# Scheduling of the background gate-row and up-weight-sum generators across the retention and mLSTM heads

A Trainium2 kernel in Tile, reviewed for correctness before it was run.

## The reference

~~~python
import jax, jax.numpy as jnp
from jax import lax
import numpy as np
D_MODEL = 1024
BATCH = 1
SEQ = 1024
DEPTH = 1
DEC_BATCH = 8
DEC_SEQ = 8
PAST_LEN = 8192
PAGE_SIZE = 128
HEAD_DIM = 128
N_RET_HEADS = 4
N_ML_HEADS = 4
RET_W = N_RET_HEADS * HEAD_DIM
ML_W = N_ML_HEADS * HEAD_DIM
MIX_W = RET_W + ML_W
IN_COLS = 4 * RET_W + 4 * ML_W + 2 * N_ML_HEADS
D_FF = 2816
CONV_W = 3
CHUNK = 128
ROPE_BASE = 10000.0
EPS = 1e-6
M_INIT = -1e30
kernel_name = "retnet_mlstm_parallel_heads_convffn_step"
def rmsnorm(x, g):
    xf = x.astype(jnp.float32)
    y = xf * lax.rsqrt(jnp.mean(xf * xf, axis=-1, keepdims=True) + EPS)
    return (y * g.astype(jnp.float32)).astype(x.dtype)
def head_groupnorm(h, g):
    mu = jnp.mean(h, axis=-1, keepdims=True)
    var = jnp.mean(jnp.square(h - mu), axis=-1, keepdims=True)
    y = (h - mu) * lax.rsqrt(var + EPS)
    B, L, H, D = h.shape
    return y.reshape(B, L, H * D) * g.astype(jnp.float32)
def rotary(x, pos):
    D = x.shape[-1]
    freqs = ROPE_BASE ** (-jnp.arange(0, D, 2, dtype=jnp.float32) / D)
    ang = pos.astype(jnp.float32)[:, None] * freqs[None, :]
    cos = jnp.cos(ang)[None, :, None, :]
    sin = jnp.sin(ang)[None, :, None, :]
    x1, x2 = x[..., : D // 2], x[..., D // 2:]
    return jnp.concatenate([x1 * cos - x2 * sin, x1 * sin + x2 * cos], axis=-1)
def to_chunks(x, c):
    B, L, H = x.shape[:3]
    x = x.reshape((B, L // c, c, H) + x.shape[3:])
    return jnp.swapaxes(jnp.moveaxis(x, 1, 0), 2, 3)
def from_chunks(x):
    nc, B, H, c, D = x.shape
    x = jnp.moveaxis(jnp.swapaxes(x, 2, 3), 0, 1)
    return x.reshape(B, nc * c, H, D)
def retention_chunked(q, k, v, S0):
    L = q.shape[1]
    H = q.shape[2]
    c = min(CHUNK, L)
    lg = jnp.log(1.0 - 2.0 ** (-5.0 - jnp.arange(H, dtype=jnp.float32)))
    idx = jnp.arange(c)
    causal = idx[:, None] >= idx[None, :]
    expo = (idx[:, None] - idx[None, :]).astype(jnp.float32)[None] * lg[:, None, None]
    dmat = jnp.where(causal[None], jnp.exp(jnp.where(causal[None], expo, 0.0)), 0.0)
    xi = jnp.exp((idx + 1).astype(jnp.float32)[None, :] * lg[:, None])
    zeta = jnp.exp((c - 1 - idx).astype(jnp.float32)[None, :] * lg[:, None])
    chunk_decay = jnp.exp(c * lg)
    def step(S, inp):
        qc, kc, vc = inp
        scores = jnp.einsum('bhnd,bhmd->bhnm', qc, kc) * dmat[None]
        out = (jnp.einsum('bhnm,bhmv->bhnv', scores, vc)
               + jnp.einsum('bhnd,bhdv->bhnv', qc, S) * xi[None, :, :, None])
        S_new = (S * chunk_decay[None, :, None, None]
                 + jnp.einsum('bhmd,bhmv->bhdv', kc * zeta[None, :, :, None], vc))
        return S_new, out
    S_fin, outs = lax.scan(step, S0, (to_chunks(q, c), to_chunks(k, c), to_chunks(v, c)))
    return from_chunks(outs), S_fin
def mlstm_chunked(q, k, v, ig, fg, C0, n0, m0):
    L = q.shape[1]
    c = min(CHUNK, L)
    logf = jax.nn.log_sigmoid(fg)
    idx = jnp.arange(c)
    causal = idx[:, None] >= idx[None, :]
    ig_c = jnp.moveaxis(ig.reshape(ig.shape[0], L // c, c, ig.shape[2]), 1, 0).swapaxes(2, 3)
    lf_c = jnp.moveaxis(logf.reshape(logf.shape[0], L // c, c, logf.shape[2]), 1, 0).swapaxes(2, 3)
    def step(carry, inp):
        C, n, m = carry
        qc, kc, vc, ic, lfc = inp
        b = jnp.cumsum(lfc, axis=-1)
        logw = b[..., :, None] - b[..., None, :] + ic[..., None, :]
        logw = jnp.where(causal, logw, -jnp.inf)
        m_t = jnp.maximum(b + m[..., None], jnp.max(logw, axis=-1))
        w = jnp.exp(logw - m_t[..., None])
        inter = jnp.exp(b + m[..., None] - m_t)
        s = jnp.einsum('bhtd,bhsd->bhts', qc, kc) * w
        num = (jnp.einsum('bhts,bhsv->bhtv', s, vc)
               + inter[..., None] * jnp.einsum('bhvd,bhtd->bhtv', C, qc))
        den_dot = jnp.sum(s, axis=-1) + inter * jnp.einsum('bhd,bhtd->bht', n, qc)
        den = jnp.maximum(jnp.abs(den_dot), jnp.exp(-m_t))
        h = num / den[..., None]
        m_new = m_t[..., -1]
        wl = jnp.exp(b[..., -1:] - b + ic - m_new[..., None])
        decay = jnp.exp(b[..., -1] + m - m_new)
        C_new = decay[..., None, None] * C + jnp.einsum('bhsv,bhsd->bhvd', vc * wl[..., None], kc)
        n_new = decay[..., None] * n + jnp.einsum('bhs,bhsd->bhd', wl, kc)
        return (C_new, n_new, m_new), h
    (C_f, n_f, m_f), outs = lax.scan(
        step, (C0, n0, m0),
        (to_chunks(q, c), to_chunks(k, c), to_chunks(v, c), ig_c, lf_c))
    return from_chunks(outs), C_f, n_f, m_f
def decoder_layer(x, pos, S_ret, C, n, m, conv_buf,
                  pre_mix_g, w_in, b_g, ret_g, ml_g, w_out, post_mix_g,
                  pre_ffn_g, w_up, conv_w, conv_b, w_down, post_ffn_g):
    B, L, _ = x.shape
    f32 = jnp.float32
    h = rmsnorm(x, pre_mix_g)
    proj = (h @ w_in).astype(f32)
    o = 0
    def take(width):
        nonlocal o
        seg = proj[..., o:o + width]
        o += width
        return seg
    q_r = take(RET_W).reshape(B, L, N_RET_HEADS, HEAD_DIM)
    k_r = take(RET_W).reshape(B, L, N_RET_HEADS, HEAD_DIM)
    v_r = take(RET_W).reshape(B, L, N_RET_HEADS, HEAD_DIM)
    g_r = take(RET_W)
    q_m = take(ML_W).reshape(B, L, N_ML_HEADS, HEAD_DIM)
    k_m = take(ML_W).reshape(B, L, N_ML_HEADS, HEAD_DIM)
    v_m = take(ML_W).reshape(B, L, N_ML_HEADS, HEAD_DIM)
    o_m = take(ML_W)
    gates = take(2 * N_ML_HEADS) + b_g.astype(f32)
    i_pre, f_pre = gates[..., :N_ML_HEADS], gates[..., N_ML_HEADS:]
    scale = HEAD_DIM ** -0.5
    q_r = rotary(q_r, pos)
    k_r = rotary(k_r, pos) * scale
    ret_out, S_new = retention_chunked(q_r, k_r, v_r, S_ret.astype(f32))
    ret_y = head_groupnorm(ret_out, ret_g) * jax.nn.silu(g_r)
    ml_out, C_new, n_new, m_new = mlstm_chunked(
        q_m, k_m * scale, v_m, i_pre, f_pre,
        C.astype(f32), n.astype(f32), m.astype(f32))
    ml_y = head_groupnorm(ml_out, ml_g) * jax.nn.sigmoid(o_m)
    mix = jnp.concatenate([ret_y, ml_y], axis=-1).astype(x.dtype) @ w_out
    x = x + rmsnorm(mix, post_mix_g)
    h2 = rmsnorm(x, pre_ffn_g)
    up = h2 @ w_up
    padded = jnp.concatenate([conv_buf.astype(up.dtype), up], axis=1)
    conv = sum(padded[:, j:j + L] * conv_w[j] for j in range(CONV_W)) + conv_b
    new_buf = padded[:, L:]
    gate, val = conv[..., :D_FF], conv[..., D_FF:]
    ffn = (jax.nn.gelu(gate.astype(f32), approximate=True) * val.astype(f32)).astype(x.dtype) @ w_down
    x = x + rmsnorm(ffn, post_ffn_g)
    return x, S_new, C_new, n_new, m_new, new_buf
def setup_inputs(seed: int = 0) -> dict:
    key = jax.random.key(seed)
    ks = jax.random.split(key, 24)
    f32 = jnp.float32
    nrm = lambda k, shape, s: jax.random.normal(k, shape, f32) * s
    gain = lambda k, shape: 1.0 + 0.05 * jax.random.normal(k, shape, f32)
    f_bias = jnp.linspace(3.0, 6.0, N_ML_HEADS, dtype=f32)
    b_gates = jnp.concatenate([
        nrm(ks[0], (DEPTH, N_ML_HEADS), 0.01),
        f_bias[None] + nrm(ks[1], (DEPTH, N_ML_HEADS), 0.01)], axis=-1)
    return {
        "x_prompt": nrm(ks[2], (BATCH, SEQ, D_MODEL), 1.0),
        "x_sample": nrm(ks[3], (DEC_BATCH, DEC_SEQ, D_MODEL), 1.0),
        "state_ret": nrm(ks[4], (DEPTH, DEC_BATCH, N_RET_HEADS, HEAD_DIM, HEAD_DIM), 0.1),
        "state_mlstm_C": nrm(ks[5], (DEPTH, DEC_BATCH, N_ML_HEADS, HEAD_DIM, HEAD_DIM), 0.1),
        "state_mlstm_n": nrm(ks[6], (DEPTH, DEC_BATCH, N_ML_HEADS, HEAD_DIM), 0.1),
        "state_mlstm_m": nrm(ks[7], (DEPTH, DEC_BATCH, N_ML_HEADS), 1.0),
        "cache_ffn_conv": nrm(ks[8], (DEPTH, DEC_BATCH, CONV_W - 1, 2 * D_FF), 1.0),
        "pre_mix_gain": gain(ks[9], (DEPTH, D_MODEL)),
        "w_in": nrm(ks[10], (DEPTH, D_MODEL, IN_COLS), D_MODEL ** -0.5),
        "b_gates": b_gates,
        "ret_head_gain": gain(ks[11], (DEPTH, RET_W)),
        "mlstm_head_gain": gain(ks[12], (DEPTH, ML_W)),
        "w_out": nrm(ks[13], (DEPTH, MIX_W, D_MODEL), MIX_W ** -0.5),
        "post_mix_gain": gain(ks[14], (DEPTH, D_MODEL)),
        "pre_ffn_gain": gain(ks[15], (DEPTH, D_MODEL)),
        "w_up": nrm(ks[16], (DEPTH, D_MODEL, 2 * D_FF), D_MODEL ** -0.5),
        "conv_w": nrm(ks[17], (DEPTH, CONV_W, 2 * D_FF), CONV_W ** -0.5),
        "conv_b": nrm(ks[18], (DEPTH, 2 * D_FF), 0.02),
        "w_down": nrm(ks[19], (DEPTH, D_FF, D_MODEL), D_FF ** -0.5),
        "post_ffn_gain": gain(ks[20], (DEPTH, D_MODEL)),
    }
def reference(x_prompt, x_sample, state_ret, state_mlstm_C, state_mlstm_n, state_mlstm_m,
              cache_ffn_conv, pre_mix_gain, w_in, b_gates, ret_head_gain, mlstm_head_gain,
              w_out, post_mix_gain, pre_ffn_gain, w_up, conv_w, conv_b, w_down, post_ffn_gain):
    f32 = jnp.float32
    Bp, Lp, _ = x_prompt.shape
    Ls = x_sample.shape[1]
    pos_p = jnp.arange(Lp, dtype=jnp.int32)
    pos_s = PAST_LEN + jnp.arange(Ls, dtype=jnp.int32)
    yp, ys = x_prompt, x_sample
    out_Sp, out_Ss, out_Cp, out_Cs = [], [], [], []
    out_np, out_ns, out_mp, out_ms, out_bp, out_bs = [], [], [], [], [], []
    for l in range(DEPTH):
        params = (pre_mix_gain[l], w_in[l], b_gates[l], ret_head_gain[l], mlstm_head_gain[l],
                  w_out[l], post_mix_gain[l], pre_ffn_gain[l], w_up[l], conv_w[l], conv_b[l],
                  w_down[l], post_ffn_gain[l])
        S0 = jnp.zeros((Bp, N_RET_HEADS, HEAD_DIM, HEAD_DIM), f32)
        C0 = jnp.zeros((Bp, N_ML_HEADS, HEAD_DIM, HEAD_DIM), f32)
        n0 = jnp.zeros((Bp, N_ML_HEADS, HEAD_DIM), f32)
        m0 = jnp.full((Bp, N_ML_HEADS), M_INIT, f32)
        buf0 = jnp.zeros((Bp, CONV_W - 1, 2 * D_FF), x_prompt.dtype)
        yp, Sp, Cp, np_, mp, bp = decoder_layer(yp, pos_p, S0, C0, n0, m0, buf0, *params)
        ys, Ss, Cs, ns, ms, bs = decoder_layer(ys, pos_s, state_ret[l], state_mlstm_C[l],
                                               state_mlstm_n[l], state_mlstm_m[l],
                                               cache_ffn_conv[l], *params)
        out_Sp.append(Sp); out_Ss.append(Ss)
        out_Cp.append(Cp); out_Cs.append(Cs)
        out_np.append(np_); out_ns.append(ns)
        out_mp.append(mp); out_ms.append(ms)
        out_bp.append(bp); out_bs.append(bs)
    return (yp, ys,
            jnp.stack(out_Sp), jnp.stack(out_Ss),
            jnp.stack(out_Cp), jnp.stack(out_Cs),
            jnp.stack(out_np), jnp.stack(out_ns),
            jnp.stack(out_mp), jnp.stack(out_ms),
            jnp.stack(out_bp), jnp.stack(out_bs))
_drawn_inputs = setup_inputs
def setup_inputs(seed=0):
    import zlib
    import numpy as np
    out = dict(_drawn_inputs(seed))
    spreads = {}
    factors = {'conv_b': 3.383}
    for name, (base, spread) in spreads.items():
        noise = np.random.default_rng([zlib.crc32(name.encode()), seed]).standard_normal(out[name].shape)
        drawn = base * np.exp(spread * noise) if base else spread * noise
        out[name] = __import__('jax').numpy.asarray(drawn.astype(out[name].dtype))
    for name, factor in factors.items():
        out[name] = (out[name] * factor).astype(out[name].dtype)
    return out
~~~

## The kernel before

This version passed the check below.

Parts that the change does not touch are left out, as marked.

~~~python
import math
from contextlib import ExitStack, nullcontext
import numpy as np
import concourse.bass as bass
import concourse.tile as tile
from concourse import mybir
from concourse._compat import with_exitstack
F32 = mybir.dt.float32
F32R = mybir.dt.float32r
BF16 = mybir.dt.bfloat16
AF = mybir.ActivationFunctionType
ALU = mybir.AluOpType
P = 128
D = 1024
KT = D // P
LP = 1024
NB = 8
LS = 8
TS = NB * LS
T = LP + TS
CH = 128
NCH = LP // CH
Q = T // 4
BLK = tuple((Q * i, Q) for i in range(4))
PAST = 8192
NH = 4
DFF = 2816
JT = DFF // P
EPS = 1e-6
NEG = -1e30
SCALE = P ** -0.5
KH = JT // 2
HB = 2 * Q
PLAIN = 2
LG = [math.log1p(-(2.0 ** (-5 - h))) for h in range(NH)]
V_PREMIX, V_POSTMIX, V_PREFFN, V_POSTFFN, V_HEAD = 0, 8, 16, 24, 32
V_CW, V_CB, V_BG = 40, 40 + 132, 40 + 176
V_N = V_BG + 2
C_ID, C_BLK, C_RM, C_RMS = 0, 128, 136, 136 + 512
C_ZE, C_XI, C_XI2 = C_RMS + 256, C_RMS + 264, C_RMS + 300
C_N = C_XI2 + 36
X_NEG, X_NEGS, X_SEL = 0, 128, 192
X_N = 192 + 1024
def _tables():
    c = np.zeros((P, C_N), np.float64)
    c[:, C_ID:C_ID + P] = np.eye(P)
    i = np.arange(P)
    s = np.arange(TS)
    up = i[:, None] <= i[None, :]
    same = s[:, None] // LS == s[None, :] // LS
    ups = same & (s[:, None] <= s[None, :])
    for h in range(NH):
        lg = LG[h]
        c[:, C_RM + h * P:C_RM + (h + 1) * P] = np.where(up, SCALE * np.exp(-(i[:, None] + 1) * lg), 0.0)
        c[:TS, C_RMS + h * TS:C_RMS + (h + 1) * TS] = np.where(
            ups, SCALE * np.exp(-(s[:, None] % LS + 1) * lg), 0.0)
        c[:, C_ZE + h] = SCALE * np.exp((CH - 1 - i) * lg)
        c[:TS, C_ZE + NH + h] = SCALE * np.exp((LS - 1 - s % LS) * lg)
        xi = np.ones((P, 9))
        xi[:, :8] = np.exp((i + 1) * lg)[:, None]
        xi[:TS, 8] = np.exp((s % LS + 1) * lg)
        c[:, C_XI + h * 9:C_XI + h * 9 + 9] = xi
        c[:, C_XI2 + h * 9:C_XI2 + h * 9 + 9] = xi * xi
    c[:TS, C_BLK:C_BLK + NB] = s[:, None] // LS == np.arange(NB)[None, :]
    x = np.zeros((P, X_N), np.float64)
    x[:, X_NEG:X_NEG + P] = np.where(up, 0.0, NEG)
    x[:, X_NEGS:X_NEGS + TS] = NEG
    x[:TS, X_NEGS:X_NEGS + TS] = np.where(ups, 0.0, NEG)
    for h in range(NH):
        for j in range(2):
            c0 = X_SEL + (j * NH + h) * P
            x[[64 * j + h, 64 * j + 32 + h], c0:c0 + P] = 1.0
    pos = np.concatenate([np.arange(LP), np.tile(PAST + np.arange(LS), NB)]).astype(np.float32)
    e = -np.arange(0, P, 2) / P
    fr = np.power(10000.0, e).astype(np.float32)
    ang = (pos[None, :] * fr[:, None]).astype(np.float32).astype(np.float64)
    rot = np.concatenate([
        np.concatenate([np.cos(ang), np.cos(ang)], 0),
        np.concatenate([-np.sin(ang), np.sin(ang)], 0)], 1)
    return c.astype(np.float32), x.astype(np.float32), rot.astype(np.float32)
@with_exitstack
def hybrid_layer_kernel(ctx: ExitStack, tc: tile.TileContext, a: dict, o: dict):
    nc = tc.nc
    PSUM = bass.MemoryType.PSUM
    pool = lambda name, **k: ctx.enter_context(tc.tile_pool(name=name, **k))
    def log_exp_tables(after=None):
        with tc.issue_after(after.ins) if after else nullcontext():
            nc.scalar.preload_act_table_set("natural_log_exp_and_others")
    log_exp_tables()
    last = {}
    cp = pool("cp", bufs=1)
    bigp = pool("bigp", bufs=1)
    wp = pool("wp", bufs=2)
    dr = pool("dr", bufs=1, space=bass.MemoryType.DRAM)
    def slot(i, name, dt=F32R):
        return (bigp if i < 8 else fp).tile([P, 4, 2 * Q], dt, tag=f"x{i}", bufs=1, name=name)
    def quadrants(name, th):
        return [tuple(slot(4 * th + 2 * kh + i, f"{name}{'hl'[i]}_{th}{kh}") for i in range(2)) for kh in range(2)]
    def qcols(b):
        return slice(Q * (b % 2), Q * (b % 2) + Q)
    def flat(name, i, **k):
        t = bigp.tile([P, KT * Q], F32, tag=f"f{i}", name=f"{name}{i}")
        return t.rearrange("p (k n) -> p k n", **k) if k else t
    def bank(p, cols, name, rows=P, dt=F32):
        t = p.tile([P, 512], dt, tag="bank", name=name)
        return t[:rows, :cols]
    def stage_w(src, name):
        st = wp.tile([P, 2 * HB], F32, tag="wst", name=f"st_{name}")[:, :D]
        nc.sync.dma_start(st, src)
        return st
    def split_w(st, name, p=None, tag="w"):
        p = p or wp
        hi = p.tile([P, D], F32R, tag=tag + "hi", name=f"wh_{name}")
        lo = p.tile([P, D], F32R, tag=tag + "lo", name=f"wl_{name}")
        return split_to(st, hi, lo)
    def split_to(x, hi, lo, eng=nc.vector, after=None):
        act, dve = after or (None, None)
        with tc.issue_after(act.ins) if act else nullcontext():
            nc.scalar.activation(hi, x, AF.Copy)
        with tc.issue_after(dve.ins) if dve and eng is nc.vector else nullcontext():
            eng.tensor_tensor(lo, x, hi.bitcast(F32), ALU.subtract)
        return hi, lo
    def load_w(src, name, p=None, tag="w"):
        return split_w(stage_w(src, name), name, p, tag)
    def dense(ps, w, x, b):
        hi, lo = w
        for k in range(KT):
            ws = slice(k * P, (k + 1) * P)
            xh, xl = (t[:, k % 4, qcols(b)] for t in x[b // 2][k // 4])
            nc.tensor.matmul(ps, hi[:, ws], xh, start=k == 0, stop=False)
            nc.tensor.matmul(ps, hi[:, ws], xl, start=False, stop=False)
            nc.tensor.matmul(ps, lo[:, ws], xh, start=False, stop=k == KT - 1)
    def rstd_small(out, v, w, name, shape):
        l = w.tile(shape, F32, tag="rs_l", name=f"l_{name}")
        nc.scalar.activation(l, v, AF.Ln)
        r = w.tile(shape, F32, tag="rs_r", name=f"r_{name}")
        last["exp"] = nc.scalar.activation(r, l, AF.Exp, scale=-0.5)
        t = w.tile(shape, F32, tag="rs_t", name=f"t_{name}")
        nc.scalar.activation(t, r, AF.Square)
        nc.vector.scalar_tensor_tensor(t, t, -0.5, v, ALU.mult, ALU.mult)
        nc.vector.scalar_tensor_tensor(out, t, 1.5, r, ALU.add, ALU.mult)
    vec = cp.tile([P, V_N], F32, name="vec")
    ones = cp.tile([P, P], F32, name="ones")
    nc.gpsimd.memset(ones, 1.0)
    eps = cp.tile([P, 1], F32, name="eps")
    nc.gpsimd.memset(eps, EPS)
    def rstd_block(ssq, out, l, r, name, after=None):
        n = out.shape[1]
        ps = bank(psB, n, f"ssqb_{name}")
        with tc.issue_after(after.ins) if after else nullcontext():
            for i, x in enumerate(ssq if type(ssq) is list else [ssq]):
                nc.tensor.matmul(ps, ones, x, start=i == 0, stop=type(ssq) is not list or i == len(ssq) - 1)
        nc.vector.tensor_scalar(out, ps, 1.0 / D, EPS, ALU.mult, ALU.add)
        nc.scalar.activation(l, ps, AF.Ln, scale=1.0 / D, bias=eps)
        nc.scalar.activation(r, l, AF.Exp, scale=-0.5)
        nc.scalar.activation(l, r, AF.Square)
        nc.vector.scalar_tensor_tensor(l, l, -0.5, out, ALU.mult, ALU.mult)
        nc.vector.scalar_tensor_tensor(out, l, 1.5, r, ALU.add, ALU.mult)
    def gain_split(x, gain, ops, b):
        for k in range(KT):
            g = vec[:, gain + k:gain + k + 1]
            hi, lo = (t[:, k % 4, qcols(b)] for t in ops[k // 4])
            nc.scalar.activation(hi, x[:, k, :], AF.Copy, scale=g)
            nc.vector.scalar_tensor_tensor(lo, x[:, k, :], g, hi.bitcast(F32), ALU.mult, ALU.subtract)
    def square_sum(x, acc, sq):
        for k in range(KT):
            o_ = sq[k % 2] if k else acc
            if k:
# ... lines 169 to 177 left out
    psA = mixctx.enter_context(tc.tile_pool(name="psA", bufs=2, space=PSUM))
    psB = mixctx.enter_context(tc.tile_pool(name="psB", bufs=6, space=PSUM))
    mpool = lambda name, **k: mixctx.enter_context(tc.tile_pool(name=name, **k))
    mp = mpool("mp", bufs=1)
    cst = mp.tile([P, C_RM], F32, name="cst")
    tab = mp.tile([P, 3 * D], F32, name="tab")
    rc = lambda c, n, rows=P: tab[:rows, 2 * T + c - C_RM:2 * T + c - C_RM + n]
    rb = mp.tile([P, T], F32, name="rb")
    ident = cst[:, C_ID:C_ID + P]
    tokp = mpool("tokp", bufs=5)
    m2 = mpool("m2", bufs=2)
    def tok(name, rows=P, dt=F32):
        return tokp.tile([P, T], dt, tag="tok", name=name)[:rows, :]
# ... lines 191 to 209 left out
    sums = [m2.tile([P, NB, 129], F32, tag=t, bufs=1, name=f"sums_{t}").rearrange("p s v -> p (s v)") for t in ("vx", "sb")]
    sqs = [m2.tile([P, Q], F32, tag="sw", name=f"sq{i}") for i in range(2)]
# ... lines 212 to 218 left out
    rcol = mp.tile([P, 9], F32, name="rcol")
# ... lines 220 to 231 left out
    idb = mp.tile([P, P], BF16, name="idb")
    negb = mp.tile([P, P], BF16, name="negb")
    vts = [mp.tile([P, 2, 129], F32, name=f"vts{i}") for i in range(3)]
    negsb = mp.tile([P, TS], BF16, name="negsb")
    qx = mp.tile([P, NB * (TS + LS)], F32, name="qx")
    nc.gpsimd.memset(qx, 0.0)
    qown = qx.rearrange("p (s t) -> p s t", s=NB)[:, :, :LS]
    sel = mp.tile([100, 2, NH, P], F32R, name="sel")
    gates = []
    def gate_proj():
        xst = m2.tile([P, X_SEL], F32, tag="vx", bufs=1, name="xst")
        nc.sync.dma_start(xst, a["cx"][:, :X_SEL])
        xsel = m2.tile([P, X_N - X_SEL], F32, tag="sb", bufs=1, name="xsel")
# ... lines 245 to 255 left out
        w = wp.tile([P, D], F32R, tag="whi", name="w_gates").rearrange("p (k c) -> p k c", k=KT)
        split_to(st[:, :, :64], w[:, :, :64], w[:, :, 64:])
        for b in range(4):
# ... lines 259 to 264 left out
            gs = m2.tile([P, Q], F32, tag="sw", name=f"gs{b}")[:64, :n]
# ... lines 266 to 271 left out
    uihl = mp.tile([100, T], F32R, name="uihl")
    cols = mp.tile([P, 9, 3 * NH], F32, name="cols")
    small = mp.tile([NH, 4, 16], F32, name="small")
# ... lines 275 to 277 left out
    def put_rows(j, r):
        p0 = 64 * j
        nc.scalar.activation(uihl[p0:p0 + NH, :], r, AF.Copy)
        nc.vector.tensor_tensor(uihl[p0 + 32:p0 + 32 + NH, :], r, uihl[p0:p0 + NH, :].bitcast(F32), ALU.subtract)
    def gate_rows():
        fg, ig = gates
        stk = yT[2][:68, 0, :]
# ... lines 285 to 377 left out
    def evac_rot(t, name):
        def f(b, ps):
            o0, n = BLK[b]
            sw = m2.tile([P, Q], F32, tag="sw", name=f"sw_{name}{b}")[:, :n]
# ... lines 382 to 391 left out
    def early_gate(hid):
        def f(b, ps):
            o0, n = BLK[b]
            z = m2.tile([P, Q], F32, tag="sw", name=f"z_{hid}{b}")[:, :n]
# ... lines 396 to 411 left out
    EARLY = (0, 1, 2, 3)
    early = []
    def mix_head(hd, ml):
        nm = ("m" if ml else "r") + str(hd)
        hid = hd + (NH if ml else 0)
        W = 129 if ml else P
# ... lines 418 to 444 left out
        sb = m2.tile([P, NB, 129], F32, tag="sb", bufs=1, name=f"sb_{nm}")
# ... lines 446 to 448 left out
        dec = m2.tile([P, 16], F32, tag="dec", name=f"dec_{nm}")
        def front(cs):
# ... lines 451 to 456 left out
            kz = m2.tile([P, 2, P], F32, tag="kz", name=f"kz_{nmc}")
# ... lines 458 to 468 left out
            if ml:
# ... lines 470 to 472 left out
                ins = nc.tensor.matmul(flat2(1), sel[:, 1, hd, :], uihl[:, cs_], start=True, stop=True)
                with tc.issue_after(ins.ins):
                    nc.tensor.matmul(flat2(0), sel[:, 0, hd, :], uihl[:, cs_], start=True, stop=False)
                wt = m2.tile([P, 2, P], F32, tag="wt", name=f"wt_{nmc}")
                for i, c in enumerate(cs):
                    nc.tensor.matmul(pb[:, 0, i, :n], idb, negb if c < 8 else negsb, start=False, stop=i == L - 1)
                for i, c in enumerate(cs):
                    nc.scalar.activation(wt[:n, i, :n], pb[:n, 0, i, :n], AF.Exp,
                                         bias=cols[:n, c, 2 * NH + hd:2 * NH + hd + 1])
                if c0 < 8:
                    nc.vector.tensor_copy(dec[:, c0:c0 + L], pb[:, 1, :, n - 1])
                else:
                    nc.vector.tensor_copy(dec[:, 8:16],
                                          flat2(1).rearrange("p (s l) -> p s l", s=NB)[:, :, LS - 1])
                qs = m2.tile([P, 2, P], F32, tag="qs", name=f"qs_{nmc}")
                qv = q[:, c0 * CH:c0 * CH + L * n].rearrange("p (i n) -> p i n", i=L)
                nc.vector.tensor_tensor(qs[:, :L, :n], qv, pb[:, 1, :L, :n], ALU.mult)
                mk = wt[:n, :L, :n]
            else:
                m = rc(C_RM + hd * P, P) if c0 < 8 else rc(C_RMS + hd * TS, TS, TS)
                mk = m.unsqueeze(1).broadcast_to([n, L, n])
            ps = bank(psB, 2 * P, f"s_{nmc}").rearrange("p (i n) -> p i n", i=2)[:n, :L, :n]
            for i, c in enumerate(cs):
                nc.tensor.matmul(ps[:, i, :], k[:, csl(c)], q[:, csl(c)], start=True, stop=True)
            pt = m2.tile([P, 2, P], F32, tag="pt", name=f"pt_{nmc}")
            nc.vector.tensor_tensor(pt[:n, :L, :n], ps, mk, ALU.mult)
            return kz, vt, qs, pt
        def stats(on, po, i0, L, n, mv, name):
            nc.scalar.activation(on[:n, i0:i0 + L, :W], po, AF.Copy)
            for i in range(i0, i0 + L):
                st = m2.tile([P, 6], F32, tag="bn", name=f"bn_{name}{i}")
                nc.vector.bn_stats(st[:n], on[:n, i, :P])
                nc.vector.bn_aggr(mv[:n, i, :], st[:n])
        def finish(on, mv, c0, L, name):
            n = rows_of(c0)
            sh = [n, L]
            small = lambda tag: m2.tile([P, 4], F32, tag=tag, name=f"{tag}_{name}")[:n, :L]
            vv, A = small("vv"), small("A")
            if ml:
                den, rd = small("den"), small("rd")
                dd = on[:n, :L, P]
                nc.vector.scalar_tensor_tensor(den, dd, -1.0, dd, ALU.mult, ALU.max)
                nc.vector.tensor_tensor(den, den, cols[:n, c0:c0 + L, hd], ALU.max)
                nc.vector.reciprocal(rd, den)
                nc.vector.tensor_tensor(vv, mv[:n, :L, 1], rd, ALU.mult)
                nc.vector.tensor_tensor(vv, vv, rd, ALU.mult)
            else:
                xs_ = lambda t: rc(t + 9 * hd + c0, L, n)
                rd = xs_(C_XI)
                nc.vector.tensor_tensor(vv, mv[:n, :L, 1], xs_(C_XI2), ALU.mult)
            nc.vector.tensor_scalar(vv, vv, EPS, None, ALU.add)
            rstd_small(A, vv, m2, name, sh)
            nc.vector.tensor_tensor(A, A, rd, ALU.mult)
            ps = bank(psB, L * n, f"yt_{name}")
            for i in range(L):
                nc.vector.tensor_scalar(on[:n, i, :P], on[:n, i, :P], mv[:n, i, 0:1], A[:, i:i + 1],
                                        ALU.subtract, ALU.mult)
                nc.tensor.transpose(ps[:, i * n:(i + 1) * n], on[:n, i, :P], ident[:n, :n])
            y = yT[hid // 2][:, hid % 2, c0 * CH:c0 * CH + L * n]
            gain = vec[:, V_HEAD + hid:V_HEAD + hid + 1]
            if hid in EARLY:
                nc.vector.scalar_tensor_tensor(y, ps, gain, y, ALU.mult, ALU.mult)
            else:
                nc.scalar.activation(y, ps, AF.Copy, scale=gain)
        def sample(kz, vt, qs, pt):
            qv = qs[:, 0, :TS] if ml else q[:, LP:]
            nc.vector.tensor_copy(qown, qv.rearrange("p (s l) -> p s l", s=NB))
            po = bank(psB, W, f"o_{nm}8", rows=TS)
            nc.tensor.matmul(po, pt[:TS, 0, :TS], vt[:TS, 0, :W], start=True, stop=False)
            for i in range(NB):
                nc.tensor.matmul(po, qx[:, i * TS:(i + 1) * TS], sb[:, i, :W], start=False, stop=i == NB - 1)
            on = m2.tile([P, 4, 129], F32, tag="on", bufs=3, name=f"on_{nm}s")
            mv = m2.tile([P, 4, 2], F32, tag="mv", bufs=3, name=f"mv_{nm}s")
            stats(on, po.unsqueeze(1), 0, 1, TS, mv, f"{nm}s")
            vx = m2.tile([TS, NB, 129], F32, tag="vx", bufs=1, name=f"vx_{nm}")[:, :, :W]
            e = nc.vector if hid > 2 else nc.gpsimd
            e.tensor_tensor(vx, vt[:TS, 0, :W].unsqueeze(1).broadcast_to([TS, NB, W]),
                            cst[:TS, C_BLK:C_BLK + NB].unsqueeze(2).broadcast_to([TS, NB, W]), ALU.mult)
            if ml:
                e.tensor_tensor(sb, sb, dec[:, 8:16].unsqueeze(2).broadcast_to([P, NB, W]), ALU.mult)
            step = 3 if ml else 4
            for j in range(0, NB, step):
                m = min(step, NB - j)
                up = bank(psB, m * W, f"us_{nm}{j}").rearrange("p (s v) -> p s v", s=m)
                nc.tensor.matmul(up, kz[:TS, 0, :], vx[:, j:j + m, :], start=True, stop=True)
                sj = sb[:, j:j + m, :W]
                if ml:
                    nc.vector.tensor_tensor(sj, sj, up, ALU.add)
                else:
                    nc.vector.scalar_tensor_tensor(sj, sj, math.exp(LS * LG[hd]), up, ALU.mult, ALU.add)
            nc.sync.dma_start(o["cs" if ml else "ss"][hd].rearrange("p (s v) -> p s v", s=NB), sb[:, :, :P])
            if ml:
                nc.sync.dma_start(o["ns"][hd], sb[:, :, P])
            return lambda: finish(on, mv, 8, 1, f"{nm}s")
        S = None
        g = math.exp(CH * LG[hd])
        group = {}
        def pair_of(c0, kz, vt, qs, pt):
            nonlocal S
            if c0 % 4 == 0:
                group["on"] = m2.tile([P, 4, 129], F32, tag="on", bufs=3, name=f"on_{nm}{c0}")
                group["mv"] = m2.tile([P, 4, 2], F32, tag="mv", bufs=3, name=f"mv_{nm}{c0}")
            on, mv = group["on"], group["mv"]
            pu = bank(psB, 2 * W, f"u_{nm}{c0}").rearrange("p (i n) -> p i n", i=2)
            po = bank(psB, 2 * W, f"o_{nm}{c0}").rearrange("p (i n) -> p i n", i=2)
            for i in range(2):
                nc.tensor.matmul(pu[:, i, :], kz[:, i, :], vt[:, i, :W], start=True, stop=True)
            prev = None
            for i in range(2):
                c = c0 + i
                with tc.issue_after(prev.ins) if prev else nullcontext():
                    prev = nc.tensor.matmul(po[:, i, :], pt[:, i, :], vt[:, i, :W], start=True, stop=c == 0)
                    if c:
                        prev = nc.tensor.matmul(po[:, i, :], qs[:, i, :] if ml else q[:, csl(c)], S,
                                                start=False, stop=True)
                S2 = m2.tile([P, 129], F32, tag="S", bufs=3, name=f"S_{nm}{c}")[:, :W]
                if c == 0:
                    nc.vector.tensor_copy(S2, pu[:, i, :])
                else:
                    nc.vector.scalar_tensor_tensor(S2, S, dec[:, c:c + 1] if ml else g, pu[:, i, :],
                                                   ALU.mult, ALU.add)
                S = S2
            stats(on, po, c0 % 4, 2, P, mv, f"{nm}{c0}")
            if c0 % 4 == 2:
                return lambda: finish(on, mv, c0 - 2, 4, f"{nm}{c0}")
        todo = None
        order = [[0, 1], [2, 3], [8], [4, 5], [6, 7]]
        ready = front(order[0])
        for i, cs in enumerate(order):
            cur, ready = ready, front(order[i + 1]) if i + 1 < len(order) else None
            done = sample(*cur) if cs == [8] else pair_of(cs[0], *cur)
            if todo:
                todo()
            todo = done
            next(rows, None)
        nc.sync.dma_start(o["cp" if ml else "sp"][hd], S)
        todo()
    sd = dr.tile([JT, P, 4, D // 2], F32, name="sd")
    def weight_sums():
        parts = [(j, c) for j in range(PLAIN, JT) for c in range(2)]
        cols = lambda c: slice(c * 256, c * 256 + 256)
        held = []
        def fetch(i):
            if i < len(parts):
                j, c = parts[i]
                g = tab[:, i % 3 * D:(i % 3 + 1) * D].rearrange("p (b n) -> p b n", b=4)
                nc.gpsimd.dma_start(g, a["wu"][j].rearrange("p (b n) -> p b n", b=4)[:, :, cols(c)])
                held.append(g)
        fetch(0)
        fetch(1)
        for i, (j, c) in enumerate(parts):
            g = held.pop(0)
            a12, a11, a22, a21 = (g[:, i, :] for i in range(4))
            for o_, x, y, op in ((a21, a11, a21, ALU.subtract), (a22, a22, a21, ALU.subtract),
                                 (a11, a22, a11, ALU.add), (a12, a12, a22, ALU.subtract)):
                nc.gpsimd.tensor_tensor(o_, x, y, op)
            nc.gpsimd.dma_start(sd[j][:, :, cols(c)], g)
            fetch(i + 2)
            if c:
                yield
    rows = iter(())
    for hd in range(NH):
        mix_head(hd, False)
        if hd == 0:
            gate_proj()
            rows = gate_rows()
    for _ in rows:
        pass
    rows = weight_sums()
    for hd in range(NH):
        mix_head(hd, True)
    for _ in rows:
        pass
    mx = []
    def mix_split(b):
        if b % 2 == 0:
            mx.append(quadrants("m", b // 2))
        o0, n = BLK[b]
        for k in range(0, KT, 2):
            hi, lo = (t[:, k % 4:k % 4 + 2, qcols(b)] for t in mx[b // 2][k // 4])
            x = yT[k // 2][:, :, o0:o0 + n]
            nc.scalar.activation(hi, x, AF.Copy)
            nc.vector.tensor_tensor(lo, x, hi.bitcast(F32), ALU.subtract)
    proj((28, late_gate(4)))
    proj((29, late_gate(5)))
    proj((30, late_gate(6)), (31, late_gate(7)), done=mix_split)
    log_exp_tables(last["sigmoid"])
    mixctx.close()
    psA = psB = pool("psF", bufs=8, space=PSUM)
    x1d = dr.tile([P, KT * T], F32, name="x1d")
    bd = dr.tile([KH, P, 7 * HB], F32, name="bd")
    BD = {n: i * HB for i, n in enumerate(("B11", "B21", "B22", "T1", "T3", "T4", "T2"))}
    def x1cols(b):
        o0, n = BLK[b]
        return x1d[:, KT * o0:KT * (o0 + n)].rearrange("p (k n) -> p k n", k=KT)
    UW = 2 + LP + 10 * NB
    CW = UW - 2
    fp = pool("fp", bufs=2)
    ttile = lambda name: fp.tile([P, 3 * Q], F32, tag="t", name=name)
    utile = lambda name, i, dt=F32: fp.tile([P, UW], dt, tag="Ux"[i % 2], name=name)
    wtag = [0]
    def wtile():
        wtag[0] += 1
        return (wp, "w") if wtag[0] % 4 in (1, 2) else (fp, "d")
    mo = [[flat("mo", 2 * kh + th, k=4) for th in range(2)] for kh in range(2)]
    quarter = lambda kh, b: mo[kh][b // 2][:, :, qcols(b)]
    wo = []
    def load_wo():
        m = len(wo)
        if m in (4, 6):
            wx.extend(slot(m + 4 + i, f"wo{'hl'[i]}{m}").rearrange("p k n -> p (k n)") for i in range(2))
        if m < 4:
            wo.append(load_w(a["wo"][m], f"out{m}", *wtile()))
        elif m < KT:
            hi, lo = (t[:, m % 2 * D:(m % 2 + 1) * D] for t in wx[-2:])
            wo.append(split_to(stage_w(a["wo"][m], f"out{m}"), hi, lo))
    wx = []
    load_wo()
    def out_proj(b, steps=()):
        steps = list(steps)
        t = ttile(f"oacc{b}")
        acc, *sq = (t[:, i * Q:(i + 1) * Q] for i in range(3))
        for i in range(KT):
            m = (i + 4 * (b == 3)) % KT
            load_wo()
            ps = bank(psA, Q, f"out{m}_{b}")
            dense(ps, wo[m], mx, b)
            nc.scalar.activation(quarter(m // 4, b)[:, m % 4, :], ps, AF.Copy,
                                 scale=vec[:, V_POSTMIX + m:V_POSTMIX + m + 1])
            last["sq"] = nc.scalar.activation(sq[i % 2] if i else acc, ps, AF.Square)
            if i:
                last["acc"] = nc.vector.tensor_tensor(acc, acc, sq[i % 2], ALU.add)
            if steps:
                steps.pop(0)()
        for f in steps:
            f()
        return [acc, *sq]
    def post_mix(b, t):
        xr, st = [], {}
        def first():
            for kh in range(2):
                x = slot(6 + kh, f"xr{kh}_{b}", F32).rearrange("p k n -> p (k n)") if b == 3 else utile(f"xr{kh}_{b}", 1)
                x = x[:, :4 * Q].rearrange("p (k n) -> p k n", k=4)
                nc.sync.dma_start(x, xcols(b)[:, 4 * kh:4 * kh + 4, :])
                xr.append(x)
            st["r"] = t[1]
            rstd_block(t[0], t[1], t[2], t[0], f"po{b}", last.get("fill"))
        def residual(kh):
            m = quarter(kh, b)
            nc.vector.tensor_tensor(m, m, st["r"].unsqueeze(1).broadcast_to([P, 4, Q]), ALU.mult)
            (nc.gpsimd if kh and b == 3 else nc.vector).tensor_tensor(m, m, xr[kh], ALU.add)
            nc.scalar.activation(xr[kh], m, AF.Square)
            nc.sync.dma_start(x1cols(b)[:, 4 * kh:4 * kh + 4, :], m)
            nc.vector.tensor_tensor(xr[kh][:, :2], xr[kh][:, :2], xr[kh][:, 2:], ALU.add)
        def scale():
            nc.vector.tensor_tensor(xr[0][:, :2], xr[0][:, :2], xr[1][:, :2], ALU.add)
            nc.vector.tensor_tensor(xr[0][:, 0], xr[0][:, 0], xr[0][:, 1], ALU.add)
            rstd_block(xr[0][:, 0], t[1], t[2], t[0], f"pf{b}", last.get("fill"))
            for k in range(KT):
                m = quarter(k // 4, b)[:, k % 4, :]
                nc.vector.scalar_tensor_tensor(m, m, vec[:, V_PREFFN + k:V_PREFFN + k + 1], st["r"],
                                               ALU.mult, ALU.mult)
        return [first, lambda: residual(0), lambda: residual(1), scale]
    X = {}
    def split(name, i, x, eng=nc.vector):
        split_to(x, *(t[:, :, qcols(i)] for t in X[name]), eng, (last["sq"], last["acc"]))
    def operands(name, s0):
        X[name] = [slot(s0 + i, f"{name}{'hl'[i]}") for i in range(2)]
    def combine(i, eng):
        q = {(kh, th): mo[kh][th][:, :, qcols(i)] for kh in range(2) for th in range(2)}
        eng.tensor_tensor(q[0, 0], q[0, 1], q[0, 0], ALU.subtract)
        nc.gpsimd.tensor_tensor(q[0, 1], q[1, 1], q[0, 1], ALU.subtract)
        eng.tensor_tensor(q[1, 1], q[1, 1], q[0, 0], ALU.subtract)
        nc.gpsimd.tensor_tensor(q[1, 0], q[1, 0], q[1, 1], ALU.subtract)
    def first_half(i):
        for kh, name in enumerate(("B1", "B2")):
            if i == 0:
                operands(name, 2 * kh)
            split(name, i, mo[kh][0][:, :, qcols(i)])
    def second_half(i):
        for kh, name in enumerate(("B4", "B3")):
            if i == 0:
                operands(name, 10 - 2 * kh)
            split(name, i, mo[kh][1][:, :, qcols(i)])
    skip = lambda: None
    spaced = lambda f: [f[0], skip, f[1], f[2], skip, f[3]]
    acc = out_proj(0)
    acc = out_proj(1, spaced(post_mix(0, acc)))
    acc = out_proj(2, spaced(post_mix(1, acc)) + [lambda: first_half(0)])
    acc = out_proj(3, spaced(post_mix(2, acc)) + [lambda: first_half(1)])
    cache = fp.tile([P, 2 * JT, 9, 2], F32, bufs=1, name="cache")
    nc.sync.dma_start(cache, a["cache"].rearrange("p (j s t) -> p j s t", j=2 * JT, s=9))
    seq = lambda v: v.rearrange("p (s t) -> p s t", s=NB)
    def weight_prep(j):
        plain = j < PLAIN
        ws = {}
        def parts(i, x, *names):
            p, tag = wtile()
            n = len(names) * D // 2
            hi = p.tile([P, D], F32R, tag=tag + "hi", name=f"wh_up{j}_{i}")[:, :n]
            lo = p.tile([P, D], F32R, tag=tag + "lo", name=f"wl_up{j}_{i}")[:, :n]
            split_to(x, hi, lo, nc.vector, (last["sq"], last["acc"]) if i in (1, 2) else None)
            for c, name in enumerate(names):
                cols = slice(c * D // 2, (c + 1) * D // 2)
                ws[name] = hi[:, cols], lo[:, cols]
        def staged(src, i):
            st = wp.tile([P, 2 * HB], F32, tag="wst", name=f"st_up{j}_{i}")[:, :D]
            nc.sync.dma_start(st.rearrange("p (b n) -> p b n", b=2), src)
            return st
        wu = a["wu"][j].rearrange("p (b n) -> p b n", b=4)
        parts(0, staged(wu[:, :2], 0), "A12", "A11")
        if plain:
            parts(3, staged(wu[:, 2:], 1), "A22", "A21")
            yield ws
            return
        yield ws
        parts(1, staged(sd[j][:, 1:3], 1), "S1", "S2")
        yield
        parts(2, staged(sd[j][:, 0::3], 2), "S4", "S3")
        yield
        st = fp.tile([P, D // 2], F32, tag="s1", bufs=1, name=f"st_up{j}_3")
        nc.sync.dma_start(st, wu[:, 2])
        parts(3, st, "A22")
        yield
    def half(U, th, i):
        b = 2 * th + i
        o0 = BLK[b][0]
        if b < 3:
            return [(U[:, 2 + o0:2 + o0 + Q], lambda v: v)]
        n1 = LP - o0
        return [(U[:, 2 + o0:2 + LP], lambda v: v[:, :n1]),
                (seq(U[:, 2 + LP:UW])[:, :, 2:], lambda v: seq(v[:, n1:]))]
    def up_products(j, ws):
        rows = []
        def begin():
            for c, jt in (("g", j), ("v", JT + j)):
                U = utile(f"U{c}{j}", j)
                nc.gpsimd.memset(U[:, 0:2], 0.0)
                nc.gpsimd.tensor_copy(seq(U[:, 2 + LP:UW])[:, :, 0:2], cache[:, jt, 1:, :])
                rows.append(U)
            return rows
        first = lambda i: half(rows[1], 0, i)[0][0]
        def add(U, th, i, ps, x=None):
            for o_, c in half(U, th, i):
                nc.vector.tensor_tensor(o_, o_ if x is None else c(x), c(ps), ALU.add)
        def add_s4(i, ps):
            for (o_, c), (x, _) in zip(half(rows[0], 1, i), half(rows[1], 1, i)):
                nc.vector.tensor_tensor(o_, x, c(ps), ALU.add)
        def add_s3(i, ps):
            add(rows[1], 1, i, ps)
            add(rows[1], 0, i, ps)
        prods = {
            "A11": ("B1", lambda i, ps: nc.scalar.activation(first(i), ps, AF.Copy)),
            "A12": ("B2", lambda i, ps: add(rows[0], 0, i, ps, first(i))),
            "S2": ("T2", lambda i, ps: add(rows[1], 0, i, ps)),
            "S1": ("T1", lambda i, ps: add(rows[1], 1, i, ps, first(i))),
            "S4": ("B3", add_s4),
            "S3": ("T3", add_s3),
            "A22": ("T4", lambda i, ps: add(rows[1], 0, i, ps)),
        }
        def product(name, i):
# ... lines 834 to 868 left out
    norm, add0, add1, scale = post_mix(3, acc)
    def plain(j, ws, rows, b):
        ops = [X[n] for n in (("B1", "B2") if b < 2 else ("B4", "B3"))]
        for U, wn in zip(rows, (("A11", "A12"), ("A21", "A22"))):
            ps = bank(psA, Q, f"up{j}_{wn[0]}{b}")
            for h, ((wh, wl), (xh, xl)) in enumerate(zip((ws[n] for n in wn), ops)):
# ... lines 875 to 912 left out
    for _ in prep:
        pass
    X["T4"] = [bigp.tile([P, 4, 2 * Q], F32R, tag=f"f{i}", name=f"T4{'hl'[i]}") for i in range(2)]
    for i in range(2):
        split("T4", i, mo[1][0][:, :, qcols(i)])
    cs_, acts_ = (flat(n, i, k=2) for n, i in (("c", 3), ("act", 2)))
    for j, _, rows in firsts:
        pair_out(j, *rows)
    for j in range(PLAIN, JT):
        ws = nxt
# ... lines 923 to 934 left out
    SEQ = (("A11", "B11"), ("A12", "B21"), ("S3", "T3"), ("S2", "T2"), ("S1", "T1"), ("S4", "B22"), ("A22", "T4"))
    PLACE = {"A11": 0, "A21": 512, "A12": 1024, "A22": 1536, "S1": 0, "S3": 512, "S4": 1024, "S2": 512}
    LAST = len(SEQ) - 1
    SLOTS = (0, 1, 2, 3, 4, 5, 10, 11, 8, 9, 6)
    raw = [slot(i, f"wd{p}", F32).rearrange("p k n -> p (k n)") for p, i in enumerate(SLOTS)]
    ring_a = [p.tile([P, D], F32R, tag=tag, name=f"ra_{tag}{i}")
              for p, tags in ((wp, ("whi", "wlo")), (fp, ("dhi", "dlo"))) for i in range(2) for tag in tags]
    ring_b = [wp.tile([P, 2 * HB], F32R, tag="wst", name=f"rb{i}") for i in range(2)]
# ... lines 943 to 1100 left out
_OUTS = {
# ... lines 1102 to 1152 left out
def kernel(**inputs):
    import concourse.bacc as _bacc
    from concourse.bass_utils import run_bass_kernel_spmd as _run
    nc = _bacc.Bacc("TRN2", target_bir_lowering=False, num_devices=1)
    arrays, a, o = {}, {}, {}
    for name, v in _layout(inputs).items():
        arrays[f"in_{name}"] = v
        a[name] = nc.dram_tensor(f"in_{name}", v.shape, F32, kind="ExternalInput").ap()
    for name, shape in _OUTS.items():
        o[name] = nc.dram_tensor(f"out_{name}", shape, F32, kind="ExternalOutput").ap()
# ... lines 1163 to 1167 left out
~~~

## The change

The kernel interleaves background work with its attention heads by advancing a generator once per chunk group. This version joins the gate-row computation and the Strassen-style sums of the up-projection weights into one chained stream. The weight sums start as soon as the gate rows are done, instead of waiting for the mLSTM heads. GpSimd and its DMA queue are then used during the retention heads.

~~~diff
--- before.py
+++ after.py
@@ -1,6 +1,7 @@
 import math
 from contextlib import ExitStack, nullcontext
+from itertools import chain
 import numpy as np
 import concourse.bass as bass
 import concourse.tile as tile
 from concourse import mybir
@@ -634,12 +635,9 @@
     for hd in range(NH):
         mix_head(hd, False)
         if hd == 0:
             gate_proj()
-            rows = gate_rows()
-    for _ in rows:
-        pass
-    rows = weight_sums()
+            rows = chain(gate_rows(), weight_sums())
     for hd in range(NH):
         mix_head(hd, True)
     for _ in rows:
         pass
~~~

## The check

The check is the build for the chip, then a run in the instruction-level simulator with its race detector on. The run must end, and the outputs must be finite and agree with the reference within bounds. The ways it can end:

A. it passes
B. a data race: two accesses to the same memory (SBUF, PSUM or DRAM) that nothing orders, a PSUM bank conflict among them
C. a semaphore race: a wait that different increments can meet, or an increment or clear that is not ordered with a wait and can change what the wait sees
D. deadlock or hang: instructions wait on each other for ever, whether the build finds the cycle, the simulator stops, or the run times out
E. NaN or inf turns up in an output or on the way
F. wrong values: finite, but they differ from the reference by more than the check allows
G. a read of memory that was never written or still holds another tile's data, or an access out of bounds
H. the build refuses the kernel: no space, an operand or instruction that the hardware rules do not allow, or a check of the builder such as low-precision accumulation
I. the chip stops the program with an error

## The review, before the run

The arithmetic is unchanged. What changes is program order, and Tile takes its dependencies from program order. The question is what each generator touches and when it is now resumed.

**Counting resumes.** `mix_head` runs `next(rows, None)` once per entry of `order`, so five times per head. The chain is installed after retention head 0. Heads 1, 2 and 3 therefore give 15 resumes before the first mLSTM head. If `gate_rows` has n yields, resume n+1 enters `weight_sums`. The old code drained `gate_rows` and created `weight_sums` only after retention head 3. Both barriers are gone.

**What `weight_sums` writes.** Its staging is `tab[:, i % 3 * D:(i % 3 + 1) * D]`, three slots of 1024 columns covering all 3072 columns of `tab`. The same tile holds live retention constants:
- The two rotary tables fill columns 0 to 2T = 2176.
- `rc` puts the constants from `C_RM` onward at 2176 to 3024, since `C_N - C_RM` = 848. These are the decay masks, zeta, xi and xi².
- `C_XI` is at 2952 to 2988 and `C_XI2` at 2988 to 3024.

**First entry.** `fetch(0)` and `fetch(1)` overwrite columns 0 to 2047. The trip i=0 runs `fetch(2)`, which overwrites 2048 to 3071, before the first yield. One resume destroys every table. Nothing in the visible code reloads them.

**Who still reads them.** A later retention head would use the rotary tables and the masks. Even an entry at the very last retention resume, number 15, is too early. `mix_head` ends with `todo()`, which is `finish` for chunks 4 to 7. That reads `xs_(C_XI2)` and `rd = xs_(C_XI)` from `tab`. A safe start needs n >= 15.

**Values.** `C_XI2` then holds `w_up` data from the A21 block, or its in-place difference `a11 - a21`. Both have random sign and a scale of about 1/32. `finish` computes `vv = var * xi2`, adds 1e-6, and `rstd_small` takes `AF.Ln` of it. About half the entries become negative, so Ln should give NaN. `A` scales `on`, which goes through the transpose into `yT`. The output projection then spreads the NaN over whole token columns of `yp`. It does not stop at a finite error.

**The other arm.** The body of `gate_rows` is not shown. With n > 15, or with real work after a fifteenth yield, `uihl` or `cols` may be incomplete when mLSTM head 0 runs `front`. That would be a read of unwritten memory. Only n = 15 with nothing left after the last yield is clean. The chain gains an early start only if n < 15, so that case is the likeliest.

**Checked and found safe:**
- Ordering: `tab` is one tracked tile. The fetch waits for earlier reads, and later reads wait for the fetch. The overwrite is ordered and deterministic, not a data race.
- Semaphores: all are generated by Tile, and none is written by hand here.
- Deadlock: `weight_sums` allocates no new slot and takes no PSUM bank. Its GpSimd work waits on earlier accesses of `tab`, its own fetches included.
- `sd`: the DRAM tile still gets each part once, and the final `for _ in rows: pass` finishes the stream before `weight_prep` reads it.
- Closure: `mix_head` looks up `rows` at call time, so the chain is seen. `chain` is imported, and an exhausted chain returns None.
- mLSTM heads read `cst`, `sel`, `uihl` and `cols`, and their visible code does not read `tab`. The old start was safe for that reason.
- Space, shapes and dtypes are unchanged.

The least trusted place is `rows = chain(gate_rows(), weight_sums())` against the sharing of `tab` between `rc` and `fetch`.

Chances: A 9%, B 2%, C 1%, D 2%, E 61%, F 15%, G 7%, H 2%, I 1%.

Forecast: E

## The result

The version produced NaN or inf.

~~~text
NonfiniteError: dt.float32@vv_r3s_3383_set:[[4, 64], [1, 1]]_acted has 31 nan elements, 48.4375%
~~~

## The repair

A later version passed the same check. Against the failing version:

~~~diff
--- before.py
+++ after.py
@@ -1,12 +1,11 @@
 import math
 from contextlib import ExitStack, nullcontext
-from itertools import chain
 import numpy as np
 import concourse.bass as bass
 import concourse.tile as tile
 from concourse import mybir
 from concourse._compat import with_exitstack
 F32 = mybir.dt.float32
 F32R = mybir.dt.float32r
 BF16 = mybir.dt.bfloat16
 AF = mybir.ActivationFunctionType
@@ -607,42 +606,48 @@
             todo = done
             next(rows, None)
         nc.sync.dma_start(o["cp" if ml else "sp"][hd], S)
         todo()
     sd = dr.tile([JT, P, 4, D // 2], F32, name="sd")
     def weight_sums():
         parts = [(j, c) for j in range(PLAIN, JT) for c in range(2)]
         cols = lambda c: slice(c * 256, c * 256 + 256)
         held = []
+        def queued(f, *args):
+            with tc.issue_after(last["sums"].ins) if "sums" in last else nullcontext():
+                last["sums"] = f(*args)
         def fetch(i):
             if i < len(parts):
                 j, c = parts[i]
                 g = tab[:, i % 3 * D:(i % 3 + 1) * D].rearrange("p (b n) -> p b n", b=4)
-                nc.gpsimd.dma_start(g, a["wu"][j].rearrange("p (b n) -> p b n", b=4)[:, :, cols(c)])
+                queued(nc.gpsimd.dma_start, g, a["wu"][j].rearrange("p (b n) -> p b n", b=4)[:, :, cols(c)])
                 held.append(g)
         fetch(0)
         fetch(1)
         for i, (j, c) in enumerate(parts):
             g = held.pop(0)
             a12, a11, a22, a21 = (g[:, i, :] for i in range(4))
             for o_, x, y, op in ((a21, a11, a21, ALU.subtract), (a22, a22, a21, ALU.subtract),
                                  (a11, a22, a11, ALU.add), (a12, a12, a22, ALU.subtract)):
-                nc.gpsimd.tensor_tensor(o_, x, y, op)
-            nc.gpsimd.dma_start(sd[j][:, :, cols(c)], g)
+                queued(nc.gpsimd.tensor_tensor, o_, x, y, op)
+            queued(nc.gpsimd.dma_start, sd[j][:, :, cols(c)], g)
             fetch(i + 2)
             if c:
                 yield
     rows = iter(())
     for hd in range(NH):
         mix_head(hd, False)
         if hd == 0:
             gate_proj()
-            rows = chain(gate_rows(), weight_sums())
+            rows = gate_rows()
+    for _ in rows:
+        pass
+    rows = weight_sums()
     for hd in range(NH):
         mix_head(hd, True)
     for _ in rows:
         pass
     mx = []
     def mix_split(b):
         if b % 2 == 0:
             mx.append(quadrants("m", b // 2))
         o0, n = BLK[b]
~~~

## Which parts matter

Each of these was run through the same check:

- only the part of the repair at lines 616 to 616 (from `def fetch(i):`) of the failing version: produced NaN or inf, as before
- only the part of the repair at lines 639 to 639 (from `rows = chain(gate_rows(), weight_sums())`) of the failing version: passed the check

## Why

**The fault.** The line `rows = chain(gate_rows(), weight_sums())` lets `weight_sums` start while retention heads are still being traced. `weight_sums` stages its weights in `tab`, and until retention head 3 is finished `tab` holds that head's constants.

**The overlap.** `fetch` writes `tab[:, i % 3 * D:(i % 3 + 1) * D]`, so three fetches cover columns 0 to 3071. `rc` reads the same tile from column 2T = 2176 onward. The first resume of `weight_sums` runs `fetch(0)`, `fetch(1)`, then `fetch(2)` in trip i=0. That trip has c=0 and does not yield, so trip i=1 also runs before control returns. After that one resume no constant is left.

**The message.** The name `vv_r3s` comes from `small("vv")` in `finish` for retention head 3, sample tokens. That closure is called with c0=8 and L=1, which fits the reported 64 rows by one column. It computes `mv[:n, :L, 1]` times `xs_(C_XI2)`. With hd=3 the column is 2T + (C_XI2 - C_RM) + 27 + 8 = 2176 + 812 + 35 = 3023.

Column 3023 lies in the third staging slot, at offset 975, inside its fourth 256-column block, which is `a21`. `fetch(2)` puts `w_up` values there for j=3, c=0, and a later trip replaces them in place with `a11 - a21`. Both have random sign.

A variance times such a number, plus `EPS`, is negative about half the time. The activation that reads `vv` is `nc.scalar.activation(l, v, AF.Ln)` in `rstd_small`. Ln of a negative number gave NaN in 31 of 64 elements, 48.4375%.

**When it was entered.** Heads 1, 2 and 3 give resumes 1 to 15. Head 3's sample `finish` is called as `todo` in the fourth trip over `order`, after resume 13 and before resume 14. So `weight_sums` was entered by resume 13. The `finish` for head 3's first four chunks is traced between resumes 12 and 13, and it was not the one reported. That suggests entry at resume 13 exactly. It is not proof, because the body of `gate_rows` is left out and the scheduler may reorder.

**Why nothing else objected.** `tab` is one tracked tile. The overwrite waits for reads traced before it, and later reads wait for the overwrite. The order is well defined, but it is the wrong order.

**The repair.** The part at line 639 restores `rows = gate_rows()`, the drain `for _ in rows: pass`, and `rows = weight_sums()` after the retention loop. That loop includes the closing `todo()` of head 3, so every visible retention read of `tab` is traced before the first fetch. This part alone passed. It is a cure, since the live range of the constants no longer meets the staging writes.

The `queued` wrapper with `tc.issue_after` chains the generator's own GpSimd instructions. The part at line 616 is the definition of `queued` without its calls, so by itself it adds an unused function, and it still gave NaN. The calls were not run without the part at line 639, but that part passed without them, so the cure does not need them. The import line only follows the removal of `chain`.

**Not settled.** The evidence does not show how many yields `gate_rows` has, what `queued` gains, or how far other constants read after the overwrite, such as the decay masks and xi, changed other outputs.

## On a chip

The fault would do harm on a chip as well: by the code, the staging transfers replace the retention constants in a well-defined order, so the later head normalisations would use weight data. The Trainium skill's page "ScalarE activation tables: per-element evaluation and per-set limits" lists special results for ±0, NaN and the infinities, but no page states what Ln returns for a negative input, so whether the chip would show NaN or finite wrong values is not shown.

## The review in hindsight

The review was right in both letter and cause. The deciding step was to ask what `weight_sums` writes. It found that the three slots cover "all 3072 columns of `tab`" and that `rc` keeps C_XI2 at columns 2988 to 3024. The next step settled the letter: it followed the sign of the replacing data into Ln and predicted that "About half the entries become negative". The run gave 48.4375%.

Its worked case was the latest possible entry, resume 15, with the closing `todo()` for chunks 4 to 7. The run failed earlier, in the sample `finish` of head 3, and was stopped at the activation rather than at `yp`. That does not weaken the argument, because the worked case was a bound: it showed that any entry within the 15 resumes is too early.

The review left open the arm with 15 or more yields in `gate_rows`, which the omitted body did not allow it to close.

## What to carry to other kernels

When background work is moved earlier, list every buffer it writes and find the last reader of the old contents in code order, including deferred closures such as a trailing `todo()`. A drain loop between two phases may be the only thing that separates two uses of one tile. Dependency tracking orders accesses as they are traced, so a write traced too early can become a well-ordered overwrite, which a race check has no cause to report. Following the sign and size of the replacing data into the next Ln helps to tell NaN from a finite error in the simulator.
